# A change to a kernel

A Trainium2 kernel in Tile for eight cores. Each change is traced through the code before it is run; then its result is given, and at the end why.

## The inputs

From the reference program:

~~~python
D_MODEL = 1024
BATCH = 1
SEQ = 1024
DEPTH = 1
CHUNK = 64
D_SHORT = D_MODEL
D_CONF = D_MODEL
SHORT_K = 3
CONF_K = 31
D_FF = -(-8 * D_MODEL // (3 * 256)) * 256
N_MOD = 6
EPS = 1e-6
LN_EPS = 1e-5
SPLITS = (D_SHORT, 2 * D_SHORT, 3 * D_SHORT,
          3 * D_SHORT + D_CONF, 3 * D_SHORT + 2 * D_CONF,
          3 * D_SHORT + 2 * D_CONF + D_MODEL)
D_IN = 3 * D_SHORT + 2 * D_CONF + 2 * D_MODEL
kernel_name = 'hybrid_shortconv_conformer_gated_block'
_drawn_inputs = setup_float32
def setup_float32(seed: int = 0) -> dict:
    key = jax.random.key(0)
    ks = jax.random.split(key, 20)
    n = jax.random.normal
    d = D_MODEL
    return {
        'x': n(ks[0], (BATCH, SEQ, d), jnp.float32),
        'c': n(ks[1], (BATCH, d), jnp.float32),
        'w_ada': n(ks[2], (DEPTH, d, N_MOD * d), jnp.float32) * (0.5 * d ** -0.5),
        'b_ada': n(ks[3], (DEPTH, N_MOD * d), jnp.float32) * 0.02,
        'norm_mix_g': 1.0 + 0.05 * n(ks[4], (DEPTH, d), jnp.float32),
        'w_in': n(ks[5], (DEPTH, d, D_IN), jnp.float32) * d ** -0.5,
        'conv_short_w': n(ks[6], (DEPTH, SHORT_K, D_SHORT), jnp.float32) * SHORT_K ** -0.5,
        'w_short_out': n(ks[7], (DEPTH, D_SHORT, d), jnp.float32) * D_SHORT ** -0.5,
        'conv_conf_w': n(ks[8], (DEPTH, CONF_K, D_CONF), jnp.float32) * CONF_K ** -0.5,
        'conv_conf_b': n(ks[9], (DEPTH, D_CONF), jnp.float32) * 0.02,
        'conf_ln_g': 1.0 + 0.05 * n(ks[10], (DEPTH, D_CONF), jnp.float32),
        'conf_ln_b': n(ks[11], (DEPTH, D_CONF), jnp.float32) * 0.02,
        'w_conf_out': n(ks[12], (DEPTH, D_CONF, d), jnp.float32) * D_CONF ** -0.5,
        'w_o': n(ks[13], (DEPTH, d, d), jnp.float32) * d ** -0.5,
        'norm_ffn_g': 1.0 + 0.05 * n(ks[14], (DEPTH, d), jnp.float32),
        'w_ffn_in': n(ks[15], (DEPTH, d, 2 * D_FF), jnp.float32) * d ** -0.5,
        'w_ffn_out': n(ks[16], (DEPTH, D_FF, d), jnp.float32) * D_FF ** -0.5,
        'final_norm_g': 1.0 + 0.05 * n(ks[17], (d,), jnp.float32),
    }
def setup_float32(seed=0):
    import zlib
    import numpy as np
    out = dict(_drawn_inputs(seed))
    spreads = {}
    factors = {'norm_mix_g': 3.012,
     'conv_conf_b': 25.169,
     'conf_ln_g': 46.514,
     'conf_ln_b': 64.0,
     'norm_ffn_g': 4.231}
    for name, (base, spread) in spreads.items():
        noise = np.random.default_rng([zlib.crc32(name.encode()), seed]).standard_normal(out[name].shape)
        drawn = base * np.exp(spread * noise) if base else spread * noise
        out[name] = __import__('jax').numpy.asarray(drawn.astype(out[name].dtype))
    for name, factor in factors.items():
        out[name] = (out[name] * factor).astype(out[name].dtype)
    return out
def setup_inputs():
    return {k: jnp.asarray(v).astype(jnp.bfloat16) for k, v in setup_float32(0).items()}
~~~

## The kernel

This version passes the check below.

~~~python
import numpy as np
import ml_dtypes
from concourse import mybir, bass
from concourse.libnrt import get_dma_mask_from_physical
from concourse.libnrt import logical_to_physical_core_id
AF = mybir.ActivationFunctionType
ALU = mybir.AluOpType
BF = mybir.dt.bfloat16
F32 = mybir.dt.float32
N8 = 8
D = 1024
FF = 2816
HF = FF // 2
NF = HF // 128
EPS = 1e-6
LN_EPS = 1e-5
HALO = 32
W = HALO + 256
UW = W + 4
def input_shard_spec():
    every = ("core_a", "core_b", "hbm")
    return {
        "w_ada": (None, every, None),
        "c": (None, every),
        "conv_conf_b": (None, "hbm"),
        "conv_short_w": (None, None, "hbm"),
        "conv_conf_w": (None, None, "hbm"),
        "w_o": (None, "hbm", None),
        "w_ffn_out": (None, "hbm", None),
    }
def bits(mask):
    return bin(mask).count("1")
def kernel(tc, ins, outs):
    nc = tc.nc
    out = outs[0]
    x = ins["x"][0]
    ident_np = np.zeros((128, 164), dtype=ml_dtypes.bfloat16)
    ident_np[:, :128] = np.eye(128)
    for s in range(4):
        ident_np[32 * s:32 * s + 32, 128:160] = np.eye(32)
    for k in range(36):
        ident_np[k, 160 + k % 4] = 1.0
    mask_np = np.ones((8, 128), dtype=np.float32)
    mask_np[0:2] = 0.0
    consts = nc.inline_tensor(ident_np, name="consts")
    masks = nc.inline_tensor(mask_np, name="masks")
    ud = nc.dram_tensor("ud", [512, UW], BF)
    gpid = nc.partition_id()
    pid = nc.sync.partition_id()
    par = pid % 2
    q = pid // 2
    ppid = nc.gpsimd.partition_id()
    tpid = nc.tensor.partition_id()
    vpid = nc.vector.partition_id()
    import contextlib
    ENG = mybir.EngineType
    with contextlib.ExitStack() as st:
        sb = st.enter_context(tc.sbuf_pool(name="sb", bufs=1))
        wp = st.enter_context(tc.sbuf_pool(name="wp", bufs=11))
        wk = st.enter_context(tc.sbuf_pool(name="wk", bufs=2))
        ps = st.enter_context(tc.psum_pool(name="ps", bufs=8))
        share = {"U4": "A", "x1": "A", "CW": "B", "hm": "B", "cw": "C", "pp": "C", "cw2": "I", "h2T": "hT",
                 "wa1": "G", "z": "G", "xn": "H", "zs": "H", "vsq": "I", "fin": "I", "c3": "J", "xa": "J",
                 "mx": "u", "sa": "cv", "ob": "xnh", "e4": "xh"}
        def T(shape, dt, name):
            return sb.tile(shape, dt, name=name, tag=share.get(name, name))
        def mmt(shape, dt, name):
            return ps.tile(shape, dt, name=name, tag="mm")
        ms1 = T([128, 512], BF, "ms1")
        ms2 = T([128, 2, 512], BF, "ms2")
        mr1 = T([36, 1, 512], BF, "mr1")
        mr2 = T([36, 2, 512], BF, "mr2")
        vr = T([128, 4, 256], BF, "vr")
        yr = T([128, 4, 256], BF, "yr")
        rp = [T([128, 1024], BF, f"rp{t}") for t in range(2)]
        re4 = T([128, 1024], BF, "re4")
        gather = T([128, 8, 1024], BF, "gather")
        recvs = [mr1[0:32], mr2[0:32], vr, yr, rp[0], rp[1], re4, gather]
        cc = st.enter_context(tc.collective(replica_groups=[list(range(8))], shared_outs=[r[:] for r in recvs], sems=17))
        s_m1, s_m2, s_v, s_y, s_p00, s_p01, s_p10, s_p11, s_e0, s_e1 = cc.sems[:10]
        s_p = [[s_p00, s_p01], [s_p10, s_p11]]
        s_e = [s_e0, s_e1]
        s_o = cc.sems[10:]
        st.enter_context(tc.manual_schedule(engines={ENG.PE, ENG.Pool, ENG.DVE, ENG.Activation}))
        def to_sib(dst, src, sem):
            for arm in tc.SwitchCoreId([ENG.Pool], n=128):
                pa = arm.pa
                cc.remote_dma(dst, src, remote_sem=sem, pid=pa.pnc ^ 1, routing_id=pa.rid,
                              dma_engine_mask=get_dma_mask_from_physical(pa.phys, pa.phys ^ 1))
            cc.wait_inc(sem, 16, acquire=[dst])
        hist = []
        def after(a, b):
            tc.add_manual_dep(a.ins, b.ins.name, mybir.DependencyInfo(mybir.DependencyClass.Sync, mybir.DependencyReason.DATA), reason="order")
        def wload(dst, src, depth=2):
            i = nc.sync.dma_start(out=dst, in_=src)
            if len(hist) >= depth:
                after(i, hist[-depth])
            hist.append(i)
            return i
        dz = T([128, 512], BF, "dz")
        nc.vector.memset(dz[:], 0.0)
        cw = T([8, 4, 512], BF, "cw")
        nc.vector.memset(cw[:], 0.0)
        wada = ins["w_ada"][0]
        wa1 = T([128, 2048], BF, "wa1")
        nc.sync.dma_start(out=wa1[:], in_=wada[:, 0:2048])
        cT = T([128, 1], BF, "cT")
        nc.scalar.dma_start(out=cT[:], in_=ins["c"].rearrange("o p -> p o"))
        nc.scalar.preload_act_table(AF.Silu)
        xh = T([32, 1024], BF, "xh")
        nc.sync.dma_start(out=xh[:], in_=x[bass.ds((q * 256 + 992) % 1024, 32), :])
        xt = T([128, 2, 1024], BF, "xt")
        nc.sync.dma_start(out=xt[:], in_=x[bass.ds(q * 256, 256), :].rearrange("(t p) d -> p t d", p=128))
        r128 = lambda ap: ap.rearrange("(r c) -> r c", c=128)
        nc.scalar.dma_start(out=mr1[32:36, 0, :], in_=ins["b_ada"][0, 0:2048].rearrange("(g c) -> g c", c=512))
        ct = T([128, 164], BF, "ct")
        nc.scalar.dma_start(out=ct[:], in_=consts[:, :])
        ident = ct[:, :128]
        eye32 = ct[:, 128:160]
        sel = ct[0:36, 160:164]
        vg = T([8, 128], BF, "vg")
        nc.scalar.dma_start(out=vg[:], in_=r128(ins["norm_mix_g"][0]))
        cs = T([128, 32], BF, "cs")
        nc.scalar.activation(cs[:], cT[:].to_broadcast([128, 32]), AF.Silu)
        NV = 40
        vecs = T([NV, 128], BF, "vecs")
        w_in = ins["w_in"][0].rearrange("(k p) (j e) -> p k j e", p=128, j=7)
        wseg = {}
        def load_in(j, pieces=2):
            t = wp.tile([128, 8, 512], BF, name=f"win{j}", tag="w")
            n = 8 // pieces
            wseg[j] = t
            return [wload(t[:, i * n:(i + 1) * n, :], w_in[:, i * n:(i + 1) * n, j, bass.ds(par * 512, 512)]) for i in range(pieces)]
        w3a, w3b = load_in(3)
        nc.sync.dma_start(out=vecs[0:8, :], in_=r128(ins["norm_ffn_g"][0]))
        nc.sync.dma_start(out=vecs[8:12, :], in_=r128(ins["conv_conf_b"][0]))
        nc.sync.dma_start(out=vecs[12:24, :], in_=ins["conv_short_w"][0].rearrange("k (t c) -> (k t) c", c=128))
        cwsrc = ins["conv_conf_w"][0]
        nc.sync.dma_start(out=cw[0:7, :, :], in_=cwsrc[0:28, :].rearrange("(j s) c -> j s c", s=4))
        nc.sync.dma_start(out=mr2[32:36], in_=ins["b_ada"][0, 2048:6144].rearrange("(h g c) -> g h c", h=2, c=512))
        nc.sync.dma_start(out=cw[7:8, 0:3, :], in_=cwsrc[28:31, :].unsqueeze(0))
        sibo = (1 - ppid % 2) * 512
        owno = (ppid % 2) * 512
        for n_, r0 in (("conf_ln_g", 24), ("conf_ln_b", 32)):
            nc.gpsimd.dma_start(out=vecs[r0:r0 + 4, :], in_=r128(ins[n_][0, bass.ds(owno, 512)]))
            nc.gpsimd.dma_start(out=vecs[r0 + 4:r0 + 8, :], in_=r128(ins[n_][0, bass.ds(sibo, 512)]))
        mask = T([128, 1], F32, "mask")
        nc.gpsimd.dma_start(out=mask[:], in_=masks[bass.ds(ppid, 1), :].rearrange("o p -> p o"))
        mhalf = T([128, 1], F32, "mhalf")
        nc.gpsimd.memset(mhalf[:], -0.5)
        ones = T([128, 128], BF, "ones")
        nc.gpsimd.memset(ones[:], 1.0 / 1024.0)
        u = T([128, 4, UW], BF, "u")
        nc.gpsimd.memset(u[:, :, W:], 0.0)
        load_in(4)
        load_in(1)
        load_in(2)
        wa2 = wp.tile([128, 4096], BF, name="wa2", tag="w")
        wload(wa2[:, 0:2048], wada[:, 2048:4096])
        wload(wa2[:, 2048:4096], wada[:, 4096:6144])
        load_in(0)
        load_in(5)
        load_in(6)
        ow = par * 512
        so = (1 - par) * 512
        def load_half(name):
            t = wp.tile([128, 8, 512], BF, name="w" + name, tag="w")
            src = ins[name][0]
            wload(t[:, 0:4, :], src[bass.ds(ow, 512), bass.ds(ow, 512)].rearrange("(k p) e -> p k e", p=128))
            wload(t[:, 4:8, :], src[bass.ds(so, 512), bass.ds(ow, 512)].rearrange("(k p) e -> p k e", p=128))
            return t
        w_o = wp.tile([128, 4, 1024], BF, name="wo", tag="w")
        for i in range(2):
            wload(w_o[:, 2 * i:2 * i + 2], ins["w_o"][0, 256 * i:256 * i + 256, :].rearrange("(k p) e -> p k e", p=128))
        w_short = load_half("w_short_out")
        w_conf = load_half("w_conf_out")
        fgr = T([128, 1024], BF, "fgr")
        wload(fgr[:], ins["final_norm_g"][:].partition_broadcast(128))
        wfi = ins["w_ffn_in"][0].rearrange("(k p) e -> p k e", p=128)
        wf = []
        for m in range(6):
            n = 256 if m < 5 else 128
            t = wp.tile([128, 8, 512], BF, name=f"wfi{m}", tag="w")
            wload(t[:, :, 0:n], wfi[:, :, bass.ds(par * HF + m * 256, n)])
            wload(t[:, :, 256:256 + n], wfi[:, :, bass.ds(par * HF + (FF + m * 256), n)])
            wf.append(t)
        wfo = []
        for m in range(3):
            n = 4 if m < 2 else 3
            t = wp.tile([128, 4, 1024], BF, name=f"wfo{m}", tag="w")
            for r in range(0, n, 2):
                e = min(r + 2, n)
                wload(t[:, r:e], ins["w_ffn_out"][0, (m * 4 + r) * 128:(m * 4 + e) * 128, :].rearrange("(k p) e -> p k e", p=128))
            wfo.append(t)
        def warm(n):
            p = mmt([128, 512], F32, "warm")
            for i in range(n):
                nc.tensor.matmul(p[:], dz[:, 0:128], dz[:], start=True, stop=True)
        warm(7)
        xn = T([128, 2, 1024], BF, "xn")
        xnh = T([32, 1024], BF, "xnh")
        ssq = T([128, 3], F32, "ssq")
        rstd = T([128, 3], F32, "rstd")
        srcs = ((xt[:, 0], xn[:, 0], 128), (xt[:, 1], xn[:, 1], 128), (xh[:], xnh[:], 32))
        def sq(i, dve):
            src, dst, n = srcs[i]
            junk = wk.tile([128, 1024], BF, name="junk", tag="junk")
            if dve:
                nc.vector.scalar_tensor_tensor(out=junk[:n], in0=src, scalar=1.0 / 1024.0, in1=src, op0=ALU.mult, op1=ALU.mult, accum_out=ssq[:n, i:i + 1])
            else:
                nc.scalar.activation(junk[:n], src, AF.Square, scale=1.0 / 32.0, accum_out=ssq[:n, i:i + 1])
        def addeps(i):
            n = srcs[i][2]
            nc.vector.tensor_scalar(out=rstd[:n, i:i + 1], in0=ssq[:n, i:i + 1], scalar1=EPS, scalar2=None, op0=ALU.add)
        def rs(i):
            n = srcs[i][2]
            nc.gpsimd.tensor_tensor(out=rstd[:n, i:i + 1], in0=rstd[:n, i:i + 1], in1=mhalf[:n], op=ALU.pow)
        def mkxn(i):
            src, dst, n = srcs[i]
            nc.vector.tensor_scalar(out=dst, in0=src, scalar1=rstd[:n, i:i + 1], scalar2=None, op0=ALU.mult)
        sq(2, True)
        addeps(2)
        p = mmt([128, 512], F32, "mp")
        for g in range(4):
            nc.tensor.matmul(p[32 * g:32 * g + 32, :], cs[:], wa1[:, g * 512:g * 512 + 512], start=True, stop=True)
        ms1w = nc.scalar.copy(ms1[:], p[:])
        after(w3b, ms1w)
        rs(2)
        inc1 = cc.remote_dma_broadcast_einops(mr1[0:32, 0, :], ms1[0:128:32, :], remote_sem=s_m1, repeat="R g n -> S (R g) n")
        cc.wait_inc(s_m1, inc1, acquire=[mr1[0:32]])
        sq(0, False)
        sq(1, True)
        mkxn(2)
        warm(5)
        vgt = mmt([128, 8], BF, "vgt")
        nc.tensor.transpose(vgt[:], vg[:], ident[0:8, 0:8])
        vgT = T([128, 8], F32, "vgT")
        nc.vector.tensor_copy(vgT[:], vgt[:])
        groups = ((0, 1, 2), (3, 4, 5), (6, 7))
        tbs = [mmt([128, 3, W], BF, f"tb{b}") for b in range(3)]
        def tps(which):
            for b, kg in enumerate(groups):
                for i, k in enumerate(kg):
                    ks = slice(k * 128, k * 128 + 128)
                    if which == 2:
                        nc.tensor.transpose(tbs[b][:, i, 0:32], xnh[:, ks], ident[0:32, 0:32])
                    else:
                        nc.tensor.transpose(tbs[b][:, i, 32 + 128 * which:160 + 128 * which], xn[:, which, ks], ident)
        tps(2)
        addeps(0)
        addeps(1)
        rs(0)
        rs(1)
        mkxn(0)
        mkxn(1)
        warm(3)
        def mod_cols(mr, nh, sh, shat, G, Gat, gcol):
            mt = mmt([128, 2, 4, 4], F32, "mt")
            for h in range(nh):
                for c in range(4):
                    nc.tensor.matmul(mt[:, h, c, :], mr[0:36, h, c * 128:c * 128 + 128], sel, start=True, stop=True)
            v24 = lambda ap: ap.rearrange("p (g c) -> p g c", c=4)
            pick = lambda at: mt[:, at[0], :, at[1]:at[1] + 2].rearrange("p c g -> p g c")
            nc.vector.scalar_tensor_tensor(out=v24(G[:]), in0=pick(Gat), scalar=1.0, in1=v24(gcol), op0=ALU.add, op1=ALU.mult)
            nc.vector.tensor_copy(v24(sh[:]), pick(shat))
        sh1 = T([128, 8], F32, "sh1")
        G1 = T([128, 8], F32, "G1")
        tps(0)
        mod_cols(mr1, 1, sh1, (0, 0), G1, (0, 2), vgT[:])
        tps(1)
        hT = T([128, 8, W], BF, "hT")
        for bi, kg in enumerate(groups):
            tb = tbs[bi]
            for i, k in enumerate(kg):
                if bi != 1:
                    nc.vector.tensor_scalar(out=hT[:, k], in0=tb[:, i], scalar1=G1[:, k:k + 1], scalar2=sh1[:, k:k + 1], op0=ALU.mult, op1=ALU.add)
                else:
                    nc.scalar.activation(hT[:, k], tb[:, i], AF.Identity, scale=G1[:, k:k + 1], bias=sh1[:, k:k + 1])
        def proj(j, t, lo, hi=W):
            p = mmt([128, 512], F32, f"p{j}_{t}_{lo}")
            n = hi - lo
            for k in range(8):
                nc.tensor.matmul(p[:, :n], wseg[j][:, k, t * 128:t * 128 + 128], hT[:, k, lo:hi], start=(k == 0), stop=(k == 7))
            return p[:, :n]
        cw2 = T([8, 16, 4, 32], BF, "cw2")
        nc.gpsimd.tensor_copy(cw2[:], cw[:].rearrange("j s (g c) -> j g s c", c=32))
        def ugroup(t):
            pv = proj(3, t, 0)
            pg = proj(4, t, 0)
            sgl = wk.tile([128, W], F32, name="sgl", tag="sgl")
            nc.scalar.activation(sgl[:], pg, AF.Tanh, scale=0.5)
            nc.vector.scalar_tensor_tensor(out=u[:, t, :W], in0=sgl[:], scalar=1.0, in1=pv, op0=ALU.add, op1=ALU.mult)
        ugroup(0)
        cwp = mmt([128, 16, 8], F32, "cwp")
        for g in range(16):
            nc.tensor.matmul(cwp[:, g, :], cw2[:, g].rearrange("j s c -> j (s c)"), ident[0:8, 0:8], start=True, stop=True)
        cwT = T([128, 128], BF, "cwT")
        nc.vector.tensor_scalar(out=cwT[:], in0=cwp[:].rearrange("p g j -> p (g j)"), scalar1=0.5, scalar2=None, op0=ALU.mult)
        CW = T([128, 128, 32], BF, "CW")
        nc.gpsimd.tensor_tensor(out=CW[:], in0=cwT[:].unsqueeze(2).to_broadcast([128, 128, 32]), in1=eye32.unsqueeze(1).to_broadcast([128, 128, 32]), op=ALU.mult)
        ugroup(1)
        vt = mmt([128, NV], BF, "vt")
        nc.tensor.transpose(vt[:], vecs[:], ident[0:NV, 0:NV])
        vT = T([128, NV], F32, "vT")
        nc.vector.tensor_copy(vT[:], vt[:])
        ugroup(2)
        ugroup(3)
        nc.vector.tensor_scalar(out=u[:, :, 0:HALO], in0=u[:, :, 0:HALO], scalar1=mask[:, 0:1], scalar2=None, op0=ALU.mult)
        nc.gpsimd.dma_start(out=ud[:, :].rearrange("(t p) m -> p t m", p=128), in_=u[:])
        U4 = T([128, 16, W], BF, "U4")
        for s in range(4):
            nc.gpsimd.dma_start(out=U4[32 * s:32 * s + 32], in_=ud[:, s:s + W].rearrange("(g c) m -> c g m", c=32))
        selr = T([36, 4, 128], BF, "selr")
        nc.vector.tensor_copy(selr[:], sel.unsqueeze(2).to_broadcast([36, 4, 128]))
        def matvec2():
            for h in range(2):
                p = mmt([128, 512], F32, f"mq{h}")
                for g in range(4):
                    lo = (h * 4 + g) * 512
                    nc.tensor.matmul(p[32 * g:32 * g + 32, :], cs[:], wa2[:, lo:lo + 512], start=True, stop=True)
                if h:
                    nc.vector.tensor_copy(ms2[:, h], p[:])
                else:
                    nc.scalar.copy(ms2[:, h], p[:])
            inc2 = cc.remote_dma_broadcast_einops(mr2[0:32], ms2[0:128:32], remote_sem=s_m2, repeat="R g h n -> S (R g) h n")
            cc.wait_inc(s_m2, inc2, acquire=[mr2[0:32]])
        cv = T([128, 4, 258], BF, "cv")
        for t in range(4):
            pc = proj(1, t, 30)
            pv = proj(2, t, 30)
            csb = wk.tile([128, 258], F32, name="csb", tag="csb")
            nc.scalar.copy(csb[:], pc)
            nc.vector.tensor_tensor(out=cv[:, t], in0=pv, in1=csb[:], op=ALU.mult)
            if t == 0:
                matvec2()
        nc.vector.tensor_scalar(out=cv[:, :, 0:2], in0=cv[:, :, 0:2], scalar1=mask[:, 0:1], scalar2=None, op0=ALU.mult)
        c3 = T([128, 4, 256], F32, "c3")
        for t in range(4):
            w3 = lambda k: vT[:, 12 + 4 * k + t:13 + 4 * k + t]
            nc.vector.tensor_scalar(out=c3[:, t], in0=cv[:, t, 0:256], scalar1=w3(0), scalar2=None, op0=ALU.mult)
            for k in (1, 2):
                nc.vector.scalar_tensor_tensor(out=c3[:, t], in0=cv[:, t, k:k + 256], scalar=w3(k), in1=c3[:, t], op0=ALU.mult, op1=ALU.add)
        ya = T([128, 4, 256], BF, "ya")
        for t in range(4):
            pb = proj(0, t, HALO)
            nc.vector.tensor_tensor(out=ya[:, t], in0=pb, in1=c3[:, t], op=ALU.mult)
        to_sib(yr[:], ya[:], s_y)
        v = T([128, 4, 256], BF, "v")
        for t in range(4):
            p = mmt([128, 512], F32, f"cv31_{t}")
            for j in range(8):
                for gg in range(4):
                    g = t * 4 + gg
                    nc.tensor.matmul(p[32 * gg:32 * gg + 32, 0:256], CW[:, g * 8 + j, :], U4[:, g, 2 + 4 * j:258 + 4 * j], start=(j == 0), stop=(j == 7))
            nc.scalar.activation(v[:, t], p[:, 0:256], AF.Identity, bias=vT[:, 8 + t:9 + t])
        to_sib(vr[:], v[:], s_v)
        gates = T([128, 2, 4, 256], BF, "gates")
        def gate_act(i, t, p, lo=0, hi=256):
            nc.scalar.activation(gates[:, i, t, lo:hi], p, AF.Tanh, scale=0.5)
        def gate(i, j, ts, lo=0, hi=256):
            for t in ts:
                gate_act(i, t, proj(j, t, HALO + lo, HALO + hi), lo, hi)
        G2 = T([128, 8], F32, "G2")
        sh2 = T([128, 8], F32, "sh2")
        mod_cols(mr2, 2, sh2, (0, 2), G2, (1, 0), vT[:, 0:8])
        grep = [T([128, 1024], BF, f"grep{i}") for i in range(2)]
        for i, (h, g0) in enumerate(((0, 0), (1, 2))):
            for n in range(2):
                p = mmt([128, 512], F32, f"grp{i}{n}")
                nc.tensor.matmul(p[:], selr[:, g0 + n], mr2[:, h], start=True, stop=True)
                nc.scalar.activation(grep[i][:, n * 512:n * 512 + 512], p[:], AF.Copy, scale=0.5 if i == 0 else 1.0)
        nc.gpsimd.tensor_tensor(out=w_o[:], in0=w_o[:], in1=grep[0][:].unsqueeze(1).to_broadcast([128, 4, 1024]), op=ALU.mult)
        gate(0, 5, range(0, 3))
        nc.scalar.preload_act_table(AF.Sqrt)
        vsq = T([128, 8, 256], BF, "vsq")
        nc.vector.tensor_tensor(out=vsq[:, 0:4], in0=v[:], in1=v[:], op=ALU.mult)
        nc.vector.tensor_tensor(out=vsq[:, 4:8], in0=vr[:], in1=vr[:], op=ALU.mult)
        st_ = mmt([128, 2, 256], F32, "stats")
        for t in range(8):
            nc.tensor.matmul(st_[:, 0], ones[:], (v if t < 4 else vr)[:, t % 4], start=(t == 0), stop=(t == 7))
        for t in range(8):
            nc.tensor.matmul(st_[:, 1], ones[:], vsq[:, t], start=(t == 0), stop=(t == 7))
        g53 = proj(5, 3, HALO)
        mu = T([128, 256], BF, "mu")
        nc.scalar.copy(mu[:], st_[:, 0])
        m2 = T([128, 256], F32, "m2")
        nc.scalar.activation(m2[:], st_[:, 0], AF.Square)
        var = T([128, 256], F32, "var")
        nc.vector.scalar_tensor_tensor(out=var[:], in0=st_[:, 1], scalar=LN_EPS, in1=m2[:], op0=ALU.add, op1=ALU.subtract)
        nc.vector.tensor_scalar(out=var[:], in0=var[:], scalar1=LN_EPS, scalar2=None, op0=ALU.max)
        lr = T([128, 256], BF, "lr")
        nc.scalar.activation(var[:], var[:], AF.Sqrt)
        def recip(h):
            hs = slice(h * 128, h * 128 + 128)
            with nc.allow_low_precision("bf16 rstd"):
                nc.vector.reciprocal(out=lr[:, hs], in_=var[:, hs])
        z = T([128, 8, 256], BF, "z")
        zs = T([128, 8, 256], BF, "zs")
        def norm_sub(eng, h, i):
            hs = slice(h * 128, h * 128 + 128)
            mub = mu[:, hs].unsqueeze(1).to_broadcast([128, 4, 128])
            eng.tensor_tensor(out=z[:, 4 * i:4 * i + 4, hs], in0=(v, vr)[i][:, :, hs], in1=mub, op=ALU.subtract)
        def norm_mul(eng, h, i):
            hs = slice(h * 128, h * 128 + 128)
            lrb = lr[:, hs].unsqueeze(1).to_broadcast([128, 4, 128])
            zi = z[:, 4 * i:4 * i + 4, hs]
            eng.tensor_tensor(out=zi, in0=zi, in1=lrb, op=ALU.mult)
        def norm_aff(h):
            hs = slice(h * 128, h * 128 + 128)
            for t in range(4, 8):
                nc.vector.tensor_scalar(out=z[:, t, hs], in0=z[:, t, hs], scalar1=vT[:, 24 + t:25 + t], scalar2=vT[:, 32 + t:33 + t], op0=ALU.mult, op1=ALU.add)
        def norm_act(h):
            hs = slice(h * 128, h * 128 + 128)
            for t in range(8 if h else 4):
                nc.scalar.activation(zs[:, t, hs], z[:, t, hs], AF.Silu, scale=vT[:, 24 + t:25 + t], bias=vT[:, 32 + t:33 + t])
            if h == 0:
                nc.scalar.activation(zs[:, 4:8, hs], z[:, 4:8, hs], AF.Silu)
        nc.scalar.preload_act_table(AF.Silu)
        gate_act(0, 3, g53)
        gate(1, 6, range(0, 2))
        gate(1, 6, range(2, 4), 0, 128)
        recip(0)
        for i in range(2):
            norm_sub(nc.vector, 0, i)
            norm_mul(nc.vector, 0, i)
        norm_aff(0)
        norm_act(0)
        recip(1)
        for i in range(2):
            norm_sub(nc.gpsimd, 1, i)
        for i in range(2):
            norm_mul(nc.gpsimd, 1, i)
        sa = T([128, 4, 256], BF, "sa")
        mx = T([128, 4, 256], BF, "mx")
        pp = T([128, 2, 1024], BF, "pp")
        x1 = T([128, 2, 1024], F32, "x1")
        h2T = T([128, 8, 256], BF, "h2T")
        def short(h):
            hs = slice(h * 128, h * 128 + 128)
            for t in range(4):
                p = mmt([128, 512], F32, f"sh{h}{t}")
                for k in range(8):
                    nc.tensor.matmul(p[:, :128], w_short[:, k, t * 128:t * 128 + 128], (ya if k < 4 else yr)[:, k % 4, hs], start=(k == 0), stop=(k == 7))
                nc.vector.scalar_tensor_tensor(out=sa[:, t, hs], in0=gates[:, 0, t, hs], scalar=1.0, in1=p[:, :128], op0=ALU.add, op1=ALU.mult)
        def conf(h, ts=range(4)):
            hs = slice(h * 128, h * 128 + 128)
            last = None
            for t in ts:
                p = mmt([128, 512], F32, f"cf{h}{t}")
                for k in range(8):
                    nc.tensor.matmul(p[:, :128], w_conf[:, k, t * 128:t * 128 + 128], zs[:, k, hs], start=(k == 0), stop=(k == 7))
                tmp = wk.tile([128, 128], BF, name="ctmp", tag="ctmp")
                nc.vector.scalar_tensor_tensor(out=tmp[:], in0=gates[:, 1, t, hs], scalar=1.0, in1=p[:, :128], op0=ALU.add, op1=ALU.mult)
                if last:
                    last()
                last = lambda t=t, tmp=tmp: nc.vector.tensor_tensor(out=mx[:, t, hs], in0=tmp[:], in1=sa[:, t, hs], op=ALU.add)
            last()
        def wout(h, n):
            hs = slice(h * 128, h * 128 + 128)
            ns = slice(n * 512, n * 512 + 512)
            p = mmt([128, 512], F32, f"wo{h}{n}")
            for k in range(4):
                nc.tensor.matmul(p[:], mx[:, k, hs], w_o[:, k, ns], start=(k == 0), stop=(k == 3))
            return p
        def wsend(h, n, p):
            ns = slice(n * 512, n * 512 + 512)
            nc.scalar.copy(pp[:, h, ns], p[:])
            to_sib(rp[h][:, ns], pp[:, h, ns], s_p[h][n])
        def wadd(h, n, p):
            ns = slice(n * 512, n * 512 + 512)
            nc.vector.tensor_tensor(out=x1[:, h, ns], in0=p[:], in1=xt[:, h, ns], op=ALU.add)
        hm = T([128, NF, 256], BF, "hm")
        ss2 = T([128, 2, 3], F32, "ss2")
        def norm2a(h, n):
            junk = wk.tile([128, 512], BF, name="junk", tag="junk")
            ns = slice(n * 512, n * 512 + 512)
            nc.vector.tensor_tensor(out=x1[:, h, ns], in0=x1[:, h, ns], in1=rp[h][:, ns], op=ALU.add)
            nc.scalar.activation(junk[:], x1[:, h, ns], AF.Square, scale=1.0 / 32.0, accum_out=ss2[:, h, n:n + 1])
        def norm2b(h):
            nc.vector.scalar_tensor_tensor(out=ss2[:, h, 2:3], in0=ss2[:, h, 0:1], scalar=EPS, in1=ss2[:, h, 1:2], op0=ALU.add, op1=ALU.add)
            nc.gpsimd.tensor_tensor(out=ss2[:, h, 2:3], in0=ss2[:, h, 2:3], in1=mhalf[:], op=ALU.pow)
        def norm2c(h):
            xn2 = wk.tile([128, 1024], BF, name="xn2", tag="junk")
            nc.vector.tensor_scalar(out=xn2[:, 0:512], in0=x1[:, h, 0:512], scalar1=ss2[:, h, 2:3], scalar2=None, op0=ALU.mult)
            nc.scalar.activation(xn2[:, 512:], x1[:, h, 512:], AF.Copy, scale=ss2[:, h, 2:3])
            return xn2
        def h2_tps(h, xn2):
            tb = [mmt([128, 3, 128], BF, f"tb2{n}") for n in range(3)]
            for k in range(8):
                nc.tensor.transpose(tb[k // 3][:, k % 3], xn2[:, k * 128:k * 128 + 128], ident)
            return tb
        def h2_evac(h, tb):
            hs = slice(h * 128, h * 128 + 128)
            for k in range(8):
                b, i = k // 3, k % 3
                if b != 1:
                    nc.vector.tensor_scalar(out=h2T[:, k, hs], in0=tb[b][:, i], scalar1=G2[:, k:k + 1], scalar2=sh2[:, k:k + 1], op0=ALU.mult, op1=ALU.add)
                else:
                    nc.scalar.activation(h2T[:, k, hs], tb[b][:, i], AF.Identity, scale=G2[:, k:k + 1], bias=sh2[:, k:k + 1])
        def ffn_in(h, ms):
            hs = slice(h * 128, h * 128 + 128)
            for m in ms:
                nf = 2 if m < 5 else 1
                p = mmt([128, 2, 256], F32, f"ff{h}{m}")
                for ab in range(2):
                    for f in range(nf):
                        for k in range(8):
                            nc.tensor.matmul(p[:, ab, f * 128:f * 128 + 128], wf[m][:, k, ab * 256 + f * 128:ab * 256 + f * 128 + 128], h2T[:, k, hs], start=(k == 0), stop=(k == 7))
                sa_ = wk.tile([128, 256], BF, name="sil", tag="sil")
                nn = nf * 128
                nc.scalar.activation(sa_[:, :nn], p[:, 0, :nn], AF.Silu)
                nc.vector.tensor_tensor(out=hm[:, 2 * m:2 * m + nf, hs], in0=p[:, 1, :nn].rearrange("p (f c) -> p f c", c=128), in1=sa_[:, :nn].rearrange("p (f c) -> p f c", c=128), op=ALU.mult)
        def scale_out(f):
            nc.vector.tensor_tensor(out=wfo[f // 4][:, f % 4], in0=wfo[f // 4][:, f % 4], in1=grep[1][:], op=ALU.mult)
        short(0)
        conf(0)
        norm_act(1)
        for n in range(2):
            p = wout(0, n)
            wsend(0, n, p)
            wadd(0, n, p)
        gate(1, 6, range(2, 4), 128, 256)
        short(1)
        norm2a(0, 0)
        conf(1, range(0, 1))
        norm2a(0, 1)
        conf(1, range(1, 3))
        norm2b(0)
        conf(1, range(3, 4))
        a = norm2c(0)
        p0 = wout(1, 0)
        wsend(1, 0, p0)
        tb = h2_tps(0, a)
        p1 = wout(1, 1)
        h2_evac(0, tb)
        wsend(1, 1, p1)
        wadd(1, 0, p0)
        wadd(1, 1, p1)
        ffn_in(0, range(0, 1))
        norm2a(1, 0)
        norm2a(1, 1)
        norm2b(1)
        ffn_in(0, range(1, 2))
        a = norm2c(1)
        ffn_in(0, range(2, 3))
        tb = h2_tps(1, a)
        h2_evac(1, tb)
        ffn_in(0, range(3, 4))
        for f in range(3):
            scale_out(f)
        ffn_in(0, range(4, 6))
        for m in range(6):
            ffn_in(1, range(m, m + 1))
            for f in range(3 + 2 * m, min(5 + 2 * m, NF)):
                scale_out(f)
        tpar = tpid % 2
        vpar = vpid % 2
        def ffn_out(off, name, post, cuts):
            for n in range(len(cuts) - 1):
                ns = slice(cuts[n], cuts[n + 1])
                p = mmt([128, cuts[n + 1] - cuts[n]], F32, f"{name}{n}")
                for f in range(NF):
                    nc.tensor.matmul(p[:], hm[:, f, bass.ds(off, 128)], wfo[f // 4][:, f % 4, ns], start=(f == 0), stop=(f == NF - 1))
                post(n, ns, p)
        e4 = T([128, 1024], BF, "e4")
        def post_a(n, ns, p):
            nc.scalar.copy(e4[:, ns], p[:])
            to_sib(re4[:, ns], e4[:, ns], s_e[n])
        ffn_out((1 - tpar) * 128, "fo0", post_a, (0, 512, 1024))
        fin = T([128, 1024], F32, "fin")
        xa = T([128, 1024], F32, "xa")
        x1f = x1[:].rearrange("p t d -> p (t d)")
        for n in range(2):
            ns = slice(n * 512, n * 512 + 512)
            nc.vector.tensor_tensor(out=xa[:, ns], in0=x1f[:, bass.ds(vpar * 1024 + n * 512, 512)], in1=re4[:, ns], op=ALU.add)
        s3 = T([128, 4], F32, "s3")
        fjunk = wk.tile([128, 1024], BF, name="fjunk", tag="junk")
        def post_b(n, ns, p):
            nc.vector.tensor_tensor(out=fin[:, ns], in0=p[:], in1=xa[:, ns], op=ALU.add)
            nc.scalar.activation(fjunk[:, ns], fin[:, ns], AF.Square, scale=1.0 / 32.0, accum_out=s3[:, n:n + 1])
            if n == 0:
                nc.vector.tensor_tensor(out=fin[:, ns], in0=fin[:, ns], in1=fgr[:, ns], op=ALU.mult)
            elif n == 1:
                nc.vector.scalar_tensor_tensor(out=s3[:, 3:4], in0=s3[:, 0:1], scalar=EPS, in1=s3[:, 1:2], op0=ALU.add, op1=ALU.add)
                nc.vector.tensor_tensor(out=fin[:, ns], in0=fin[:, ns], in1=fgr[:, ns], op=ALU.mult)
        ffn_out(tpar * 128, "fo1", post_b, (0, 512, 768, 1024))
        nc.vector.tensor_tensor(out=s3[:, 3:4], in0=s3[:, 3:4], in1=s3[:, 2:3], op=ALU.add)
        nc.gpsimd.tensor_tensor(out=s3[:, 3:4], in0=s3[:, 3:4], in1=mhalf[:], op=ALU.pow)
        nc.vector.tensor_tensor(out=fin[:, 768:], in0=fin[:, 768:], in1=fgr[:, 768:], op=ALU.mult)
        ob = T([128, 1024], BF, "ob")
        nc.vector.tensor_scalar(out=ob[:, 384:], in0=fin[:, 384:], scalar1=s3[:, 3:4], scalar2=None, op0=ALU.mult)
        nc.scalar.activation(ob[:, 0:384], fin[:, 0:384], AF.Copy, scale=s3[:, 3:4])
        tot = [0] * 8
        for arm in tc.SwitchCoreId([ENG.Pool], n=512):
            pa = arm.pa
            rank = arm.logical % 8
            if rank == 0:
                continue
            dst = logical_to_physical_core_id(arm.logical - rank, arm.node_id_4, trn_type="TRN2")
            m = get_dma_mask_from_physical(pa.phys, dst)
            if arm.node_id_4 == 0 and arm.logical < 8:
                tot[rank] = bits(m)
            cc.remote_dma(gather[:, rank, :], ob[:], remote_sem=s_o[rank - 1], pid=dst & 7, routing_id=pa.rid, dma_engine_mask=m)
        orow = out[0].rearrange("(r p) d -> p r d", p=128)
        with tc.If(gpid == 0):
            nc.sync.dma_start(out=orow[:, 0, :], in_=ob[:])
            for eng, rs_ in ((nc.scalar, (1, 5, 7)), (nc.sync, (2, 4, 6, 3))):
                for r in rs_:
                    cc.wait_inc(s_o[r - 1], tot[r], acquire=[gather[:, r, :]])
                    eng.dma_start(out=orow[:, r, :], in_=gather[:, r, :])
~~~

## The check

Each version is built for the chip and then run in the instruction-level simulator with its race detector on. The run must end, and the outputs must be finite and agree with the reference within bounds. A version can fail by a data race, a semaphore race, a deadlock, NaN or inf, wrong values, a read of memory that it has not written, or a refusal by the build. The simulator fills memory that was never written with NaN and refuses most reads of bytes that still belong to an earlier tile. Tile gives a tile its slot at its first write; tiles of one tag take their slots in the order in which the code first writes them, while other ready work may be reordered; a deadlock over slots is found when the kernel is built.

## Change 1, to the kernel above

~~~diff
--- before.py
+++ after.py
@@ -44,14 +44,15 @@
     mask_np[0:2] = 0.0
     consts = nc.inline_tensor(ident_np, name="consts")
     masks = nc.inline_tensor(mask_np, name="masks")
+    pair_np = np.tile(np.eye(64, dtype=np.float32), (2, 2))
+    pairs = nc.inline_tensor(pair_np, name="pairs")
     ud = nc.dram_tensor("ud", [512, UW], BF)
     gpid = nc.partition_id()
     pid = nc.sync.partition_id()
     par = pid % 2
     q = pid // 2
     ppid = nc.gpsimd.partition_id()
-    tpid = nc.tensor.partition_id()
-    vpid = nc.vector.partition_id()
+    vpar = nc.vector.partition_id() % 2
     import contextlib
     ENG = mybir.EngineType
     with contextlib.ExitStack() as st:
@@ -73,14 +74,14 @@
         vr = T([128, 4, 256], BF, "vr")
         yr = T([128, 4, 256], BF, "yr")
         rp = [T([128, 1024], BF, f"rp{t}") for t in range(2)]
-        re4 = T([128, 1024], BF, "re4")
-        gather = T([128, 8, 1024], BF, "gather")
+        re4 = T([128, 2, 512], BF, "re4")
+        gather = T([128, 8, 2, 512], BF, "gather")
         recvs = [mr1[0:32], mr2[0:32], vr, yr, rp[0], rp[1], re4, gather]
-        cc = st.enter_context(tc.collective(replica_groups=[list(range(8))], shared_outs=[r[:] for r in recvs], sems=17))
+        cc = st.enter_context(tc.collective(replica_groups=[list(range(8))], shared_outs=[r[:] for r in recvs], sems=24))
         s_m1, s_m2, s_v, s_y, s_p00, s_p01, s_p10, s_p11, s_e0, s_e1 = cc.sems[:10]
         s_p = [[s_p00, s_p01], [s_p10, s_p11]]
         s_e = [s_e0, s_e1]
-        s_o = cc.sems[10:]
+        s_o = [cc.sems[10:17], cc.sems[17:24]]
         st.enter_context(tc.manual_schedule(engines={ENG.PE, ENG.Pool, ENG.DVE, ENG.Activation}))
         def to_sib(dst, src, sem):
             for arm in tc.SwitchCoreId([ENG.Pool], n=128):
@@ -174,8 +175,11 @@
             wload(w_o[:, 2 * i:2 * i + 2], ins["w_o"][0, 256 * i:256 * i + 256, :].rearrange("(k p) e -> p k e", p=128))
         w_short = load_half("w_short_out")
         w_conf = load_half("w_conf_out")
-        fgr = T([128, 1024], BF, "fgr")
-        wload(fgr[:], ins["final_norm_g"][:].partition_broadcast(128))
+        fgr = T([128, 512], BF, "fgr")
+        for h in range(2):
+            wload(fgr[64 * h:64 * h + 64], ins["final_norm_g"][512 * h:512 * h + 512].partition_broadcast(64))
+        pairm = T([128, 128], F32, "pairm")
+        wload(pairm[:], pairs[:, :])
         wfi = ins["w_ffn_in"][0].rearrange("(k p) e -> p k e", p=128)
         wf = []
         for m in range(6):
@@ -509,7 +513,7 @@
                 sa_ = wk.tile([128, 256], BF, name="sil", tag="sil")
                 nn = nf * 128
                 nc.scalar.activation(sa_[:, :nn], p[:, 0, :nn], AF.Silu)
-                nc.vector.tensor_tensor(out=hm[:, 2 * m:2 * m + nf, hs], in0=p[:, 1, :nn].rearrange("p (f c) -> p f c", c=128), in1=sa_[:, :nn].rearrange("p (f c) -> p f c", c=128), op=ALU.mult)
+                nc.vector.tensor_tensor(out=hm[:, 2 * m:2 * m + nf, bass.ds((vpar if h else 1 - vpar) * 128, 128)], in0=p[:, 1, :nn].rearrange("p (f c) -> p f c", c=128), in1=sa_[:, :nn].rearrange("p (f c) -> p f c", c=128), op=ALU.mult)
         def scale_out(f):
             nc.vector.tensor_tensor(out=wfo[f // 4][:, f % 4], in0=wfo[f // 4][:, f % 4], in1=grep[1][:], op=ALU.mult)
         short(0)
@@ -553,58 +557,84 @@
             ffn_in(1, range(m, m + 1))
             for f in range(3 + 2 * m, min(5 + 2 * m, NF)):
                 scale_out(f)
-        tpar = tpid % 2
-        vpar = vpid % 2
-        def ffn_out(off, name, post, cuts):
-            for n in range(len(cuts) - 1):
-                ns = slice(cuts[n], cuts[n + 1])
-                p = mmt([128, cuts[n + 1] - cuts[n]], F32, f"{name}{n}")
-                for f in range(NF):
-                    nc.tensor.matmul(p[:], hm[:, f, bass.ds(off, 128)], wfo[f // 4][:, f % 4, ns], start=(f == 0), stop=(f == NF - 1))
-                post(n, ns, p)
-        e4 = T([128, 1024], BF, "e4")
-        def post_a(n, ns, p):
-            nc.scalar.copy(e4[:, ns], p[:])
-            to_sib(re4[:, ns], e4[:, ns], s_e[n])
-        ffn_out((1 - tpar) * 128, "fo0", post_a, (0, 512, 1024))
-        fin = T([128, 1024], F32, "fin")
-        xa = T([128, 1024], F32, "xa")
         x1f = x1[:].rearrange("p t d -> p (t d)")
-        for n in range(2):
-            ns = slice(n * 512, n * 512 + 512)
-            nc.vector.tensor_tensor(out=xa[:, ns], in0=x1f[:, bass.ds(vpar * 1024 + n * 512, 512)], in1=re4[:, ns], op=ALU.add)
+        def ffn_out(off, name, r, lo, hi):
+            p = mmt([128, hi - lo], F32, f"{name}{r}_{lo}")
+            for f in range(NF):
+                for h in range(2):
+                    nc.tensor.matmul(p[64 * h:64 * h + 64, :], hm[:, f, off + 64 * r:off + 64 * r + 64], wfo[f // 4][:, f % 4, 512 * h + lo:512 * h + hi], start=(f == 0), stop=(f == NF - 1))
+            return p
+        x1r = T([128, 2, 512], F32, "x1r")
+        for r in range(2):
+            for h in range(2):
+                nc.sync.dma_start(out=x1r[64 * h:64 * h + 64, r, :], in_=x1f[64 * r:64 * r + 64, bass.ds(par * 1024 + 512 * h, 512)])
+        e4 = T([128, 2, 512], BF, "e4")
+        for r in range(2):
+            p = ffn_out(0, "fo0", r, 0, 512)
+            nc.scalar.copy(e4[:, r], p[:])
+            to_sib(re4[:, r], e4[:, r], s_e[r])
+        fin = T([128, 2, 512], F32, "fin")
+        xa = T([128, 2, 512], F32, "xa")
         s3 = T([128, 4], F32, "s3")
-        fjunk = wk.tile([128, 1024], BF, name="fjunk", tag="junk")
-        def post_b(n, ns, p):
-            nc.vector.tensor_tensor(out=fin[:, ns], in0=p[:], in1=xa[:, ns], op=ALU.add)
-            nc.scalar.activation(fjunk[:, ns], fin[:, ns], AF.Square, scale=1.0 / 32.0, accum_out=s3[:, n:n + 1])
-            if n == 0:
-                nc.vector.tensor_tensor(out=fin[:, ns], in0=fin[:, ns], in1=fgr[:, ns], op=ALU.mult)
-            elif n == 1:
-                nc.vector.scalar_tensor_tensor(out=s3[:, 3:4], in0=s3[:, 0:1], scalar=EPS, in1=s3[:, 1:2], op0=ALU.add, op1=ALU.add)
-                nc.vector.tensor_tensor(out=fin[:, ns], in0=fin[:, ns], in1=fgr[:, ns], op=ALU.mult)
-        ffn_out(tpar * 128, "fo1", post_b, (0, 512, 768, 1024))
-        nc.vector.tensor_tensor(out=s3[:, 3:4], in0=s3[:, 3:4], in1=s3[:, 2:3], op=ALU.add)
-        nc.gpsimd.tensor_tensor(out=s3[:, 3:4], in0=s3[:, 3:4], in1=mhalf[:], op=ALU.pow)
-        nc.vector.tensor_tensor(out=fin[:, 768:], in0=fin[:, 768:], in1=fgr[:, 768:], op=ALU.mult)
-        ob = T([128, 1024], BF, "ob")
-        nc.vector.tensor_scalar(out=ob[:, 384:], in0=fin[:, 384:], scalar1=s3[:, 3:4], scalar2=None, op0=ALU.mult)
-        nc.scalar.activation(ob[:, 0:384], fin[:, 0:384], AF.Copy, scale=s3[:, 3:4])
-        tot = [0] * 8
-        for arm in tc.SwitchCoreId([ENG.Pool], n=512):
-            pa = arm.pa
-            rank = arm.logical % 8
-            if rank == 0:
-                continue
-            dst = logical_to_physical_core_id(arm.logical - rank, arm.node_id_4, trn_type="TRN2")
-            m = get_dma_mask_from_physical(pa.phys, dst)
-            if arm.node_id_4 == 0 and arm.logical < 8:
-                tot[rank] = bits(m)
-            cc.remote_dma(gather[:, rank, :], ob[:], remote_sem=s_o[rank - 1], pid=dst & 7, routing_id=pa.rid, dma_engine_mask=m)
-        orow = out[0].rearrange("(r p) d -> p r d", p=128)
+        rstd3 = T([128, 2], F32, "rstd3")
+        ob = T([128, 2, 512], BF, "ob")
+        fjunk = wk.tile([128, 2, 512], BF, name="fjunk", tag="junk")
+        for r in range(2):
+            nc.vector.tensor_tensor(out=xa[:, r], in0=x1r[:, r], in1=re4[:, r], op=ALU.add)
+        def resid(r, i, lo, hi, p):
+            nc.vector.tensor_tensor(out=fin[:, r, lo:hi], in0=p[:], in1=xa[:, r, lo:hi], op=ALU.add)
+            nc.scalar.activation(fjunk[:, r, lo:hi], fin[:, r, lo:hi], AF.Square, scale=1.0 / 32.0, accum_out=s3[:, i:i + 1])
+        def gmul(r, lo, hi):
+            nc.vector.tensor_tensor(out=fin[:, r, lo:hi], in0=fin[:, r, lo:hi], in1=fgr[:, lo:hi], op=ALU.mult)
+        def pairsum(r, cols):
+            p = mmt([128, 1], F32, f"pr{r}")
+            for k, i in enumerate(cols):
+                nc.tensor.matmul(p[:], pairm[:], s3[:, i:i + 1], start=(k == 0), stop=(k == len(cols) - 1))
+            return p
+        def final_rstd(r, p):
+            nc.vector.tensor_scalar(out=rstd3[:, r:r + 1], in0=p[:], scalar1=EPS, scalar2=None, op0=ALU.add)
+            nc.gpsimd.tensor_tensor(out=rstd3[:, r:r + 1], in0=rstd3[:, r:r + 1], in1=mhalf[:], op=ALU.pow)
+        tot = [[0] * 8, [0] * 8]
+        def collect(r):
+            for arm in tc.SwitchCoreId([ENG.Pool], n=512):
+                pa = arm.pa
+                rank = arm.logical % 8
+                if rank == 0:
+                    continue
+                dst = logical_to_physical_core_id(arm.logical - rank, arm.node_id_4, trn_type="TRN2")
+                m = get_dma_mask_from_physical(pa.phys, dst)
+                if arm.node_id_4 == 0 and arm.logical < 8:
+                    tot[r][rank] = bits(m)
+                cc.remote_dma(gather[:, rank, r, :], ob[:, r], remote_sem=s_o[r][rank - 1], pid=dst & 7, routing_id=pa.rid, dma_engine_mask=m)
+        p0 = ffn_out(128, "fo1", 0, 0, 512)
+        resid(0, 0, 0, 512, p0)
+        gmul(0, 0, 512)
+        p1 = ffn_out(128, "fo1", 1, 0, 256)
+        q0 = pairsum(0, (0,))
+        final_rstd(0, q0)
+        resid(1, 1, 0, 256, p1)
+        nc.scalar.activation(ob[:, 0], fin[:, 0], AF.Copy, scale=rstd3[:, 0:1])
+        collect(0)
+        p2 = ffn_out(128, "fo1", 1, 256, 512)
+        gmul(1, 0, 256)
+        resid(1, 2, 256, 512, p2)
+        q1 = pairsum(1, (1, 2))
+        final_rstd(1, q1)
+        gmul(1, 256, 512)
+        nc.vector.tensor_scalar(out=ob[:, 1, 192:], in0=fin[:, 1, 192:], scalar1=rstd3[:, 1:2], scalar2=None, op0=ALU.mult)
+        nc.scalar.activation(ob[:, 1, 0:192], fin[:, 1, 0:192], AF.Copy, scale=rstd3[:, 1:2])
+        collect(1)
+        orow = out[0].rearrange("(k r p) (h d) -> h p k r d", r=2, p=64, h=2)
+        def store(eng, src, k, r):
+            for h in range(2):
+                eng.dma_start(out=orow[h, :, k, r, :], in_=src[64 * h:64 * h + 64])
         with tc.If(gpid == 0):
-            nc.sync.dma_start(out=orow[:, 0, :], in_=ob[:])
+            store(nc.sync, ob[:, 0], 0, 0)
+            for k in (2, 1, 4, 5, 6, 3, 7):
+                cc.wait_inc(s_o[0][k - 1], tot[0][k], acquire=[gather[:, k, 0, :]])
+                store(nc.sync, gather[:, k, 0, :], k, 0)
+            store(nc.sync, ob[:, 1], 0, 1)
             for eng, rs_ in ((nc.scalar, (1, 5, 7)), (nc.sync, (2, 4, 6, 3))):
-                for r in rs_:
-                    cc.wait_inc(s_o[r - 1], tot[r], acquire=[gather[:, r, :]])
-                    eng.dma_start(out=orow[:, r, :], in_=gather[:, r, :])
+                for k in rs_:
+                    cc.wait_inc(s_o[1][k - 1], tot[1][k], acquire=[gather[:, k, 1, :]])
+                    store(eng, gather[:, k, 1, :], k, 1)
~~~

### Trace

1. The diff, hunk by hunk.
- New inline DRAM tensor `pairs` [128,128] F32. `tpid`/`vpid` go; `vpar` is now built at the top from the Vector id.
- `re4` becomes [128,2,512] BF and `gather` [128,8,2,512] BF. `sems` goes 17 to 24, and `s_o` becomes two lists of seven.
- `fgr` shrinks to [128,512] BF, loaded as two 64-partition halves. New `pairm` is [128,128] F32.
- The `hm` write in `ffn_in` takes a runtime column offset.
- The tail is rewritten: `ffn_out` fills two 64-partition halves of a PSUM tile. `x1r` [128,2,512] F32 and `rstd3` [128,2] F32 are new; `e4`, `fin`, `xa`, `ob`, `fjunk` change shape. `pairsum`, `collect(r)` and `store` are new.

2. Does the token order in `hm` still match? The offset is `(vpar if h else 1 - vpar) * 128`. On an even core h=0 goes to 128 and h=1 to 0; on an odd core h=0 goes to 0 and h=1 to 128. The core's own half is therefore always at 128, the sibling's at 0. `ffn_out(0, "fo0", ...)` feeds `to_sib`, and `ffn_out(128, "fo1", ...)` keeps its own half. Consistent.

3. PSUM of `ffn_out`: the output is `p[64 * h:64 * h + 64, :]`, stationary 128x64, moving at most 512 columns, the fp32 output in one bank. The groups for h=0 and h=1 are open together, both with `start=(f == 0)`. The Trainium skill's PSUM page says `first_mm` clears the bank only on the 32-partition quadrants written. h=0 covers quadrants 0 and 1, h=1 covers 2 and 3, so neither clears the other. The contraction uses all rows, so these are column tiles, not different row tiles.

4. Row mapping: partition 64h+p, slot r carries token 64r+p and columns 512h onward. `x1r[64 * h:64 * h + 64, r, :]` reads `x1f[64 * r:64 * r + 64, bass.ds(par * 1024 + 512 * h, 512)]`: block `par`, rows 64r, columns 512h. For par=1, r=1, h=1 that is columns 1536 to 2047 of 2048, in bounds. `fgr[64 * h:...]` holds columns 512h. `orow` maps output row 128k+64r+p and half h to `src[64 * h:...]`. All agree, and core k owns rows 128k.

5. `pairsum`: `pairm` is `np.tile(np.eye(64), (2, 2))`, so output m is the sum of s3 at m and at m±64. For r=0 column 0 is used; for r=1 columns 1 and 2. Each is written by `accum_out=s3[:, i:i + 1]` in a `resid` ahead of its `pairsum`. EPS is added once in `final_rstd`. Both operands are F32 in SBUF, the output is F32 in PSUM, and Pool's pow touches only `rstd3` and `mhalf`, both in SBUF. Legal and complete.

6. Could the queues cross? PE: p0, p1, q0, p2, q1. DVE: resid 0, gmul 0, the EPS add on q0, resid 1. ACT: square 0, square 1, ob 0, square 2, ob 1. Pool: pow 0, collect(0), pow 1, collect(1). q0 needs square 0, which needs p0; ob 0 needs pow 0, which needs q0; square 1 needs p1. Nothing points backward. Eight `mm` slots hold p1, q0, p2, q1 with earlier tiles released.

7. Semaphores: `cc.sems[10:17]` and `cc.sems[17:24]` give seven each. Rank 1 uses index 0, rank 7 index 6. Each has one sender and one wait, with `tot[r][rank]`. No semaphore counts two transfers. `collect(0)` reads `ob[:, 0]`, and later writes touch only `ob[:, 1]`.

8. `x1r` is read by DVE as `xa = x1r + re4`. It is filled on the sync queue after the last `norm2a` write, a dependence that Tile tracks. Its name is absent from `share`, so it has a slot of its own, 4096 bytes per partition. Does SBUF hold it? The sum needs bytes.

9. `wp`: 11 x 8192 = 90112. `wk`, two slots each: junk 2048, sgl 1152, csb 1032 padded to 1056, ctmp 256, sil 512: 5024 x 2 = 10048. Together 100160.

10. `sb` before the change, padded to 32 bytes:
- ms1 1024, ms2 2048, mr1 1024, mr2 2048, vr and yr 4096, rp 4096, re4 2048, gather 16384, dz 1024: 33792.
- C 4096, G 4096, cT 32, xh 2048, xt 4096, ct 352, vg 256, cs 64, vecs 256, mask and mhalf 64, ones 256: 15616, running 49408.
- u 2336, H 4096, xnh 2048, ssq, rstd, vgT, sh1, G1 160, hT 4608, I 4096, cwT 256, B 8192, vT 160, A 9216: 35168, running 84576.
- selr 1024, cv 2080, J 4096, ya and v 4096, gates 4096, G2 and sh2 64, grep 4096, fgr 2048, mu, m2, var, lr 3072, ss2 and s3 64: 24736, running 109312.
Total with step 9: 209472.

11. The Trainium skill's SBUF page gives 224 KiB active less 16 KiB of descriptor scratch, about 208 KiB, or 212992 bytes. Before the change 3520 bytes were free. The change adds x1r 4096, pairm 512 and rstd3 32 and removes 1024 from `fgr`: net 3616. The new total is 213088, 96 bytes too many. The reshaped `re4`, `gather`, `e4`, `fin`, `xa`, `ob` and `fjunk` keep their sizes, so nothing offsets it.

12. How firm is 96 bytes? Without padding, small tiles and csb would give back 262 bytes (cT 30, ct 24, mask and mhalf 56, ssq and rstd 40, cv 16, ss2 8, s3 16, rstd3 24, csb 48), and the total would be 212826, which fits. Padding to 32 bytes per partition is the stated allocation rule, so the padded sum stands. The skill's 208 KiB is approximate, and that leaves doubt.

13. Weighing: data layout, PSUM flags, semaphores and queue order all close. The one fault found is space: `x1r = T([128, 2, 512], F32, "x1r")` on a tag of its own pushes the padded total just past the usable partition. That would be met at build on every schedule. The forecast is a refusal for lack of space, with a real chance of passing because the margin is so thin.

Verdict before the run: the build refuses it (chance of passing: 30 in 100).

### Result

The version was refused by the build.

~~~text
ValueError: Not enough space for pool "wk" with 9.8125 kb per partition, max_allocated=0 in MemoryType.SB. There was 9.5625 kb per partition left
Pool allocated at kernel.py:70
~~~

## Trying a fix

Steps 8 to 11 found this. The message gives pool "wk" as wanting 9.8125 kb, 10048 bytes, with 9792 left: 256 short, where step 11 counted 96. The repair must free that much; `gates` is dead by then and has the 4096 bytes of `x1r`.

~~~diff
--- before.py
+++ after.py
@@ -63,5 +63,5 @@
         share = {"U4": "A", "x1": "A", "CW": "B", "hm": "B", "cw": "C", "pp": "C", "cw2": "I", "h2T": "hT",
                  "wa1": "G", "z": "G", "xn": "H", "zs": "H", "vsq": "I", "fin": "I", "c3": "J", "xa": "J",
-                 "mx": "u", "sa": "cv", "ob": "xnh", "e4": "xh"}
+                 "mx": "u", "sa": "cv", "ob": "xnh", "e4": "xh", "x1r": "gates"}
         def T(shape, dt, name):
             return sb.tile(shape, dt, name=name, tag=share.get(name, name))
~~~

The shared tag returns 4096 bytes, so "wk" has 13888 left for 10048. The last reads of `gates` are in `conf(1, range(3, 4))` on DVE, ahead of `norm2a(1, 1)`, for which the `x1r` loads wait in any case; no cycle arises. The remaining risk is a fault in the rewritten tail that the refusal hid, such as the split PSUM groups or the fourteen output semaphores; steps 3 and 7 hold, so passing is likely. Chance of passing: 83 in 100.

The patched version passed the check.

The version with `x1r` on the tag of `gates` passed, which confirms that space was the fault and that the rewritten tail passes too; it was not run on a chip. The patch cures the fault for the check and keeps the whole change. It gives up nothing that the code shows: `gates` is last read before the `norm2a(1, 1)` write that `x1r` awaits. Tag `H`, last read in `conf(1, range(3, 4))`, also has 4096 bytes.

## Why change 1 failed

The rule is that, without `offset=`, a tag holds its slots, here one in the pool with `bufs=1`, for as long as the pool is open, here the whole kernel, however short its tile's life. A name absent from `share` is its own tag, so `x1r` added its full size although many tiles were dead by then.

That one slot per tag comes from the code; that pool `wk` is made after `sb` and `wp` and gets only what they leave comes from the code and the message. Before the change the rows of `x1` were read in place through `x1f`, and no tile like `x1r` existed.

Undoing the net growth of 3616 bytes leaves 3360 bytes free in the passing kernel, so the growth did not fit.

On a chip. The build refuses this version, so no program exists and nothing reaches a chip.

The trace in hindsight. The forecast was right, by the real cause: steps 8 to 11 decided it. The `wk` sum of step 9 matches the message exactly.

Step 11 is false in "3520 bytes were free" and "96 bytes too many": the message implies 3360 free and 256 too many. The 160 bytes between are not in the printed tiles; likely the budget is smaller than the 212992 taken from the approximate 208 KiB.

The result settles the doubt of step 12: the space does run out. The layout, PSUM, semaphore and queue checks of steps 2 to 7 were not run on the refused version; the patched version, which keeps those lines, passed.

To carry over. When a change adds a tile under a new name and little space is left, add over all SBUF pools open together the padded bytes of every tag times its `bufs`, check whether the name shares a slot, and treat a page's approximate limit as uncertain by a few hundred bytes.
